# A change to a kernel

A Trainium2 kernel in Tile. Each change is traced through the code before it is run; then its result is given, and at the end why.

## The inputs

From the reference program:

~~~python
D_MODEL = 2048
BATCH = 1
SEQ = 256
DEPTH = 1
HEAD_DIM = 128
N_HEADS_A = 8
N_HEADS_B = 8
MIX_WIDTH = (N_HEADS_A + N_HEADS_B) * HEAD_DIM
KV_RANK = 256
IDX_HEADS = 16
IDX_DIM = 64
TOPK_MAX = 256
N_BUCKETS = 32
MAX_DISTANCE = 128
D_FF = 5632
CONV_WIDTH = 3
Q_BLOCK = 128
EPS = 1e-6
COL_SIZES = (
    N_HEADS_A * HEAD_DIM,
    KV_RANK,
    IDX_HEADS * IDX_DIM,
    IDX_DIM,
    IDX_HEADS,
    N_HEADS_B * HEAD_DIM,
    N_HEADS_B * HEAD_DIM,
    N_HEADS_B * HEAD_DIM,
    N_HEADS_B,
)
D_IN = sum(COL_SIZES)
kernel_name = 'hymba_dsa_fox_convffn_layer'
_drawn_inputs = setup_inputs
def setup_inputs(seed: int = 0) -> dict:
    key = jax.random.key(seed)
    ks = jax.random.split(key, 15)
    f32 = jnp.float32
    n = lambda k, s: jax.random.normal(k, s, f32)
    return {
        'x': n(ks[0], (BATCH, SEQ, D_MODEL)),
        'w_in': n(ks[1], (DEPTH, D_MODEL, D_IN)) * D_MODEL ** -0.5,
        'kv_norm_g': 1.0 + 0.02 * n(ks[2], (DEPTH, KV_RANK)),
        'w_uk': n(ks[3], (DEPTH, N_HEADS_A, HEAD_DIM, KV_RANK)) * KV_RANK ** -0.5,
        'w_uv': n(ks[4], (DEPTH, N_HEADS_A, KV_RANK, HEAD_DIM)) * KV_RANK ** -0.5,
        't5_table': 0.5 * n(ks[5], (N_BUCKETS, N_HEADS_A)),
        'fgate_b': 3.0 + 0.1 * n(ks[6], (DEPTH, N_HEADS_B)),
        'w_o': n(ks[7], (DEPTH, MIX_WIDTH, D_MODEL)) * MIX_WIDTH ** -0.5,
        'norm1_g': 1.0 + 0.02 * n(ks[8], (DEPTH, D_MODEL)),
        'norm2_g': 1.0 + 0.02 * n(ks[9], (DEPTH, D_MODEL)),
        'w_up': n(ks[10], (DEPTH, D_MODEL, 2 * D_FF)) * D_MODEL ** -0.5,
        'conv_w': 0.5 * n(ks[11], (DEPTH, CONV_WIDTH, 2 * D_FF)),
        'conv_b': 0.02 * n(ks[12], (DEPTH, 2 * D_FF)),
        'w_down': n(ks[13], (DEPTH, D_FF, D_MODEL)) * D_FF ** -0.5,
        'final_g': 1.0 + 0.02 * n(ks[14], (D_MODEL,)),
    }
def setup_inputs(seed=0):
    import zlib
    import numpy as np
    out = dict(_drawn_inputs(seed))
    spreads = {}
    factors = {'kv_norm_g': 8.0, 'fgate_b': 35.696, 'norm2_g': 4.828, 'conv_b': 4.455, 'final_g': 7.749}
    for name, (base, spread) in spreads.items():
        noise = np.random.default_rng([zlib.crc32(name.encode()), seed]).standard_normal(out[name].shape)
        drawn = base * np.exp(spread * noise) if base else spread * noise
        out[name] = __import__('jax').numpy.asarray(drawn.astype(out[name].dtype))
    for name, factor in factors.items():
        out[name] = (out[name] * factor).astype(out[name].dtype)
    return out
~~~

## The kernel

This version passes the check below. Lines that stand in the diff are not repeated here, as marked.

~~~python
import math
from contextlib import ExitStack
import numpy as np
import concourse.bass as bass
import concourse.tile as tile
from concourse import mybir
from concourse._compat import with_exitstack
from concourse.masks import make_identity
F32 = mybir.dt.float32
F32R = mybir.dt.float32r
AF = mybir.ActivationFunctionType
ALU = mybir.AluOpType
T = 256
DM = 2048
KT = DM // 128
FF = 5632
FT = FF // 128
EPS = 1e-6
BIG = 1e30
HEADS = 8
# ... lines 21 to 26 stand in the diff
          out: bass.AP):
    nc = tc.nc
    pe, act, dve, pool = nc.tensor, nc.scalar, nc.vector, nc.gpsimd
    PSUM = bass.MemoryType.PSUM
    const = ctx.enter_context(tc.tile_pool(name="const", bufs=1))
    wpool = ctx.enter_context(tc.tile_pool(name="weights", bufs=3))
    tmp = ctx.enter_context(tc.tile_pool(name="tmp", bufs=2))
    psa = ctx.enter_context(tc.tile_pool(name="psa", bufs=3, space=PSUM))
    psb = ctx.enter_context(tc.tile_pool(name="psb", bufs=5, space=PSUM))
    dram = ctx.enter_context(tc.tile_pool(name="dram", bufs=1, space=bass.MemoryType.DRAM))
# ... lines 37 to 51 stand in the diff
            dve.tensor_sub(l, src, f32(h))
# ... lines 53 to 112 stand in the diff
        ps = psb.tile([128, 512], F32, name="att")
        for tt in range(2):
# ... lines 115 to 121 stand in the diff
        with ExitStack() as actx:
# ... lines 123 to 160 stand in the diff
            nc.scalar.dma_start(f32(kx)[64:128, :, 1], f32(kx)[0:64, :, 0])
# ... lines 162 to 215 stand in the diff
                    dv = d[:, :2 * nk].rearrange("p (a k) -> p a k", a=2)
                    ts = slice(tt * 128, tt * 128 + 128)
# ... lines 218 to 224 stand in the diff
                        w = tm[:, tt, 64 + 2 * i + a:65 + 2 * i + a]
                        r = rl[:, a * nk:a * nk + nk]
                        if i == 0 and a == 0:
# ... lines 228 to 256 stand in the diff
                for tt in range(2):
                    ts = slice(tt * 128, tt * 128 + 128)
                    o = lg[:, tt * T:tt * T + T]
                    pe.matmul(o, q[:, 0, ts], k[:, 0], start=True, stop=False)
                    pe.matmul(o, q[:, 0, ts], k[:, 1], start=False, stop=False)
                    pe.matmul(o, q[:, 1, ts], k[:, 0], start=False, stop=True)
                p = ap2.tile([128, 384], F32, name="p")
                st = ap2.tile([128, 8], F32, name="st")
                for i, (o, n, w) in enumerate(((256, 256, 0), (0, 128, 256))):
                    pv = p[:, w:w + n]
                    dve.tensor_tensor_reduce(out=pv, in0=lg[:, o:o + n], in1=comb[:, w:w + n], op0=ALU.add,
                                             op1=ALU.min, scale=-1.0, scalar=3e38, accum_out=st[:, i:i + 1])
                    act.activation(pv, pv, AF.Exp, bias=st[:, i:i + 1], scale=-1.0,
                                   accum_out=st[:, 2 + i:3 + i])
# ... lines 271 to 282 stand in the diff
                    for a, b in ((0, ph), (0, pl_), (1, ph)):
                        pe.matmul(o[:, :T], v[:, a, kt, col:col + 128], b[:, w:w + 256],
# ... lines 285 to 290 stand in the diff
                for half in range(2):
                    for q_, (wh, wl) in enumerate(load(win[nxt + half], 2048)):
                        for j in range(4):
                            k = half * 8 + q_ * 4 + j
                            c = slice(j * 256, j * 256 + 256)
                            for tt in range(2):
                                ts = slice(tt * 128, tt * 128 + 128)
                                a = accs[tt][:, 0]
# ... lines 299 to 317 stand in the diff
                    pe.matmul(nk[:, :T], sel, nhl[:, 1], start=False, stop=True)
                    cb = ap2.tile([128, 384], F32, name="comb")
                    for tt, w, n in ((1, 0, 256), (0, 256, 128)):
# ... lines 321 to 398 stand in the diff
                    dve.scalar_tensor_tensor(c, u[:, j:j + T], vt[:, CW + 3 * f + j:CW + 3 * f + j + 1], c,
                                             op0=ALU.mult, op1=ALU.add)
                cs.append(c)
# ... lines 402 to 417 stand in the diff
    nf = np.maximum(n, 1).astype(np.float32)
    large = ex + (np.log(nf / np.float32(ex)) / np.float32(math.log(MAXD / ex))
                  * np.float32(NB - ex)).astype(np.int32)
    return np.where(n < ex, n, np.minimum(large, NB - 1))
def _layout(i):
    f = lambda n: np.asarray(i[n])
    asc = np.ascontiguousarray
    def tiles(w, n):
        k, c = w.shape
        return asc(w.reshape(k // 128, 128, c // n, n).transpose(2, 1, 0, 3).reshape(c // n, 128, k // 128 * n))
    def cols(v):
        return v.reshape(-1, 128).T
    w = f("w_in")[0]
    cut = np.cumsum([1024, 256, 1024, 64, 16, 1024, 1024, 1024])
    aq, akv, aiq, aik, aiw, bq, bk, bv, bf = np.split(w, cut, axis=1)
    misc = np.zeros((DM, 128), np.float32)
# ... lines 434 to 440 stand in the diff
    win = asc(np.concatenate(parts))
    uk = f("w_uk")[0].reshape(4, 2, 128, 2, 128).transpose(0, 4, 3, 1, 2)
    uv = f("w_uv")[0].reshape(4, 2, 2, 128, 128).transpose(0, 3, 2, 1, 4)
    wkv = asc(np.stack([uk, uv], axis=2).reshape(4, 128, 1024))
    wo = f("w_o")[0]
    wo = tiles(np.concatenate([wo[1024:], wo[:1024]]), 128)
    def pairs(a):
        s = a.shape[:-1]
        return np.swapaxes(a.reshape(s + (2, FT, 128)), -3, -2).reshape(s + (2 * FF,))
    wup = tiles(pairs(f("w_up")[0]), 128)
    wdn = tiles(f("w_down")[0], 128)
    vec = np.zeros((128, NVEC), np.float32)
    vec[:, G1:G1 + 16], vec[:, G2:G2 + 16], vec[:, GF:GF + 16] = (
        cols(f("norm1_g")[0]), cols(f("norm2_g")[0]), cols(f("final_g")))
    vec[:, KVG:KVG + 2] = cols(f("kv_norm_g")[0])
    vec[96:104, FB] = f("fgate_b")[0]
    vec[:, CW:CW + 264] = pairs(f("conv_w")[0]).reshape(3, 88, 128).transpose(2, 1, 0).reshape(128, 264)
    vec[:, CB:CB + 88] = cols(pairs(f("conv_b")[0]))
    dist = np.maximum(255 - np.arange(384), 0)
    onehot = (np.arange(NB)[:, None] == _bucket(dist)[None]).astype(np.float32)
    xT = asc(f("x")[0].T.reshape(KT, 128, T).transpose(1, 0, 2))
    return {"xT": xT, "vec": vec, "onehot": onehot, "table": asc(f("t5_table")), "win": win, "wkv": wkv,
            "wo": wo, "wup": wup, "wdn": wdn}
def kernel(**inputs):
    import concourse.bacc as _bacc
    import concourse.tile as _tile
    from concourse.bass_utils import run_bass_kernel_spmd as _run
    arrays = _layout(inputs)
    nc = _bacc.Bacc("TRN2", target_bir_lowering=False, num_devices=1)
    args = [nc.dram_tensor(n, a.shape, mybir.dt.from_np(a.dtype), kind="ExternalInput").ap()
            for n, a in arrays.items()]
    args.append(nc.dram_tensor("out", (128, KT, T), F32, kind="ExternalOutput").ap())
    with _tile.TileContext(nc) as tc:
        layer(tc, *args)
    r = _run(nc, [arrays], core_ids=[0])
    got = r.results[0]["out"]
    return np.ascontiguousarray(got.transpose(2, 1, 0).reshape(1, T, DM))
~~~

## The check

Each version is built for the chip and then run in the instruction-level simulator with its race detector on. The run must end, and the outputs must be finite and agree with the reference within bounds. A version can fail by a data race, a semaphore race, a deadlock, NaN or inf, wrong values, a read of memory that it has not written, or a refusal by the build. The simulator fills memory that was never written with NaN and refuses most reads of bytes that still belong to an earlier tile. Tile gives a tile its slot at its first write; tiles of one tag take their slots in the order in which the code first writes them, while other ready work may be reordered; a deadlock over slots is found when the kernel is built.

## Change 1, to the kernel above

~~~diff
--- before.py
+++ after.py
@@ -21,6 +21,9 @@
 NB, MAXD = 32, 128
 G1, G2, GF, KVG, FB, CW, CB = 0, 16, 32, 48, 50, 51, 51 + 264
 NVEC = CB + 88
+NG = CW
+WB = 4
+L_QK, L_SM, L_TP = 2600, 3200, 1900
 @with_exitstack
 def layer(ctx: ExitStack, tc: tile.TileContext, xT: bass.AP, vec: bass.AP, onehot: bass.AP,
           table: bass.AP, win: bass.AP, wkv: bass.AP, wo: bass.AP, wup: bass.AP, wdn: bass.AP,
@@ -37,15 +40,12 @@
     def f32(ap):
         return ap.bitcast(F32)
     vt = const.tile([128, NVEC], F32, name="vt")
-    nc.scalar.dma_start(vt, vec)
+    nc.scalar.dma_start(vt[:, :NG], vec[:, :NG])
     x_sb = const.tile([128, KT, T], F32, name="x_sb")
-    for c in range(4):
-        nc.sync.dma_start(x_sb[:, 4 * c:4 * c + 4], xT[:, 4 * c:4 * c + 4])
     xg = const.tile([128, KT, 2, T], F32R, name="xg")
     ident = const.tile([128, 128], F32, name="ident")
-    make_identity(nc, ident)
     ones = const.tile([128, 2], F32, name="ones")
-    dve.memset(ones, 1.0)
+    mhalf = const.tile([128, 2], F32, name="mhalf")
     def split(h, l, src, scale=None):
         if scale is None:
             act.activation(h, src, AF.Copy)
@@ -53,60 +53,82 @@
         else:
             act.activation(h, src, AF.Copy, scale=scale)
             dve.scalar_tensor_tensor(l, src, scale, f32(h), op0=ALU.mult, op1=ALU.subtract)
+    clock = [0.0]
+    queue = []
+    def step(job):
+        try:
+            job[0] = clock[0] + next(job[1])
+        except StopIteration:
+            queue.remove(job)
+    def tick(ns):
+        clock[0] += ns
+        for job in list(queue):
+            if job in queue and job[0] <= clock[0]:
+                step(job)
+    def later(gen, lag):
+        job = [clock[0] + lag, gen]
+        queue.append(job)
+        return job
+    def finish(*jobs):
+        for job in jobs or list(queue):
+            while job in queue:
+                step(job)
+    def halves(raw, n):
+        for o in range(0, n, 1024):
+            m = min(1024, n - o)
+            wh = wpool.tile([128, 1024], F32R, name="wh", bufs=WB)
+            wl = wpool.tile([128, 1024], F32R, name="wl", bufs=WB)
+            split(wh[:, :m], wl[:, :m], raw[:, o:o + m])
+            yield wh, wl
     def load(src, n):
         raw = wpool.tile([128, 2048], F32, name="raw")
         nc.sync.dma_start(raw[:, :n], src)
-        parts = []
-        for o in range(0, n, 1024):
-            m = min(1024, n - o)
-            wh = wpool.tile([128, 1024], F32R, name="wh")
-            wl = wpool.tile([128, 1024], F32R, name="wl")
-            split(wh[:, :m], wl[:, :m], raw[:, o:o + m])
-            parts.append((wh, wl))
-        return parts
+        return list(halves(raw, n))
+    def mac(acc, wh, wl, r, first, last):
+        pe.matmul(acc, wh, r, start=first, stop=False, skip_group_check=True)
+        pe.matmul(acc[:, 0], wl, r[:, 0], start=False, stop=last, skip_group_check=True)
+    def evict(acc):
+        t = tmp.tile([128, T], F32, name="ev_t")
+        act.activation(t, acc[:, 1], AF.Copy)
+        return acc[:, 0], t
     def proj(srcs, rhs):
         acc = psa.tile([128, 2, T], F32, name="acc")
         n = sum(s.shape[-1] for s in srcs) // 128
         k = 0
         for s in srcs:
             for wh, wl in load(s, s.shape[-1]):
-                for j in range(8):
-                    if k == n:
-                        break
-                    r = rhs(k)
+                for j in range(min(8, n - k)):
                     c = slice(j * 128, j * 128 + 128)
-                    pe.matmul(acc, wh[:, c], r, start=(k == 0), stop=False, skip_group_check=True)
-                    pe.matmul(acc[:, 0], wl[:, c], r[:, 0], start=False, stop=(k == n - 1),
-                              skip_group_check=True)
+                    mac(acc, wh[:, c], wl[:, c], rhs(k), k == 0, k == n - 1)
                     k += 1
-        t = tmp.tile([128, T], F32, name="ev_t")
-        act.activation(t, acc[:, 1], AF.Copy)
-        return acc[:, 0], t
+                    tick(325)
+        return evict(acc)
     def xrhs(k):
         return xg[:, k]
-    def proj_in(i, scale=None):
-        a, t = proj([win[i]], xrhs)
+    def scaled(ev, scale=None):
+        a, t = ev
         u = tmp.tile([128, T], F32, name="ev_u", bufs=3)
         dve.tensor_add(u, a, t)
         if scale is not None:
             pool.tensor_mul(u, u, scale)
         return u
-    def token_scale(sqsum, width):
+    def proj_in(i, scale=None):
+        return scaled(proj([win[i]], xrhs), scale)
+    def token_scale(sqsums, width):
         ps = psb.tile([128, 512], F32, name="att")
         for tt in range(2):
-            pe.matmul(ps[:, tt:tt + 1], sqsum[:, tt * 128:tt * 128 + 128], ones[:, 0:1],
-                      start=True, stop=True)
+            for n, q in enumerate(sqsums):
+                pe.matmul(ps[:, tt:tt + 1], q[:, tt * 128:tt * 128 + 128], ones[:, 0:1],
+                          start=(n == 0), stop=(n == len(sqsums) - 1))
         v = tmp.tile([128, 2], F32, name="ts_v")
         dve.tensor_scalar(v, ps[:, 0:2], 1.0 / width, EPS, op0=ALU.mult, op1=ALU.add)
-        s = tmp.tile([128, 2], F32, name="ts_s")
-        act.activation(s, v, AF.Sqrt)
         r = tmp.tile([128, 2], F32, name="ts_r")
-        dve.reciprocal(r, s)
+        pool.tensor_tensor(r, v, mhalf, op=ALU.pow)
         e = tmp.tile([128, 2], F32, name="ts_e")
         dve.tensor_mul(e, r, r)
         dve.tensor_mul(e, e, v)
         dve.tensor_scalar(e, e, -0.5, 1.5, op0=ALU.mult, op1=ALU.add)
-        r2 = tmp.tile([128, 2], F32, name="ts_r2", bufs=2)
+        r2 = tmp.tile([128, 2], F32, name="ts_r2")
         dve.tensor_mul(r2, r, e)
         return r2
     def along_free(r):
@@ -115,7 +137,6 @@
             pe.matmul(ps[:, tt * 128:tt * 128 + 128], r[:, tt:tt + 1].to_broadcast([128, 128]), ident,
                       start=True, stop=True)
         return ps[:, :T]
-    mix = None
     with ExitStack() as mctx:
         mixp = mctx.enter_context(tc.tile_pool(name="mixp", bufs=1))
         mix = mixp.tile([128, 16, 2, T], F32R, name="mix")
@@ -123,38 +144,75 @@
             ap1 = actx.enter_context(tc.tile_pool(name="ap1", bufs=1))
             ap2 = actx.enter_context(tc.tile_pool(name="ap2", bufs=2))
             sq = ap1.tile([128, T], F32, name="sqsum")
+            rs1 = ap1.tile([128, 2], F32, name="rs1")
+            rb = ap1.tile([128, T], F32, name="rb")
+            rbq = ap1.tile([128, T], F32, name="rbq")
+            def squares(c):
+                s4 = ap1.tile([128, 4, T], F32, name="s4", tag="e0")
+                act.activation(s4, x_sb[:, 4 * c:4 * c + 4], AF.Square)
+                p4 = sq if c == 0 else tmp.tile([128, T], F32, name="p4", bufs=1)
+                dve.tensor_reduce(p4, s4.rearrange("p k t -> p t k"), axis=mybir.AxisListType.X, op=ALU.add)
+                if c:
+                    pool.tensor_add(sq, sq, p4)
+            def norm1():
+                yield 700
+                dve.tensor_copy(rs1, token_scale([sq], DM))
+                yield 1600
+                ps = along_free(rs1)
+                act.activation(rb, ps, AF.Copy)
+                act.activation(rbq, ps, AF.Copy, scale=128.0 ** -0.5)
+            accs = [psa.tile([128, 2, T], F32, name="acc") for _ in range(3)]
+            accs.append(psb.tile([128, 2, T], F32, name="att"))
+            evs = []
             for c in range(4):
-                for k in range(4 * c, 4 * c + 4):
-                    split(xg[:, k, 0], xg[:, k, 1], x_sb[:, k], vt[:, G1 + k:G1 + k + 1])
-                s4 = ap2.tile([128, 4, T], F32, name="s4", tag="early", bufs=1)
-                act.activation(s4, x_sb[:, 4 * c:4 * c + 4], AF.Square)
+                raw = wpool.tile([128, 2048], F32, name="raw")
                 if c == 0:
-                    dve.tensor_reduce(sq, s4.rearrange("p k t -> p t k"), axis=mybir.AxisListType.X, op=ALU.add)
+                    for n in range(2):
+                        nc.sync.dma_start(x_sb[:, 2 * n:2 * n + 2], xT[:, 2 * n:2 * n + 2])
+                        nc.sync.dma_start(raw[:, n * 1024:n * 1024 + 1024], win[0][:, n * 1024:n * 1024 + 1024])
+                    nc.sync.dma_start(vt[:, NG:], vec[:, NG:])
+                    make_identity(nc, ident)
+                    dve.memset(ones, 1.0)
+                    dve.memset(mhalf, -0.5)
                 else:
-                    p4 = tmp.tile([128, T], F32, name="p4")
-                    dve.tensor_reduce(p4, s4.rearrange("p k t -> p t k"), axis=mybir.AxisListType.X, op=ALU.add)
-                    pool.tensor_add(sq, sq, p4)
-            r1 = token_scale(sq, DM)
-            rs1 = ap1.tile([128, 2], F32, name="rs1")
-            dve.tensor_copy(rs1, r1)
-            rb_ps = along_free(rs1)
-            rb = ap1.tile([128, T], F32, name="rb")
-            act.activation(rb, rb_ps, AF.Copy)
-            rbq = ap1.tile([128, T], F32, name="rbq")
-            act.activation(rbq, rb_ps, AF.Copy, scale=128.0 ** -0.5)
+                    nc.sync.dma_start(x_sb[:, 4 * c:4 * c + 4], xT[:, 4 * c:4 * c + 4])
+                    nc.sync.dma_start(raw, win[c])
+                parts = []
+                for n, p in enumerate(halves(raw, 2048)):
+                    for k in (4 * c + 2 * n, 4 * c + 2 * n + 1):
+                        split(xg[:, k, 0], xg[:, k, 1], x_sb[:, k], vt[:, G1 + k:G1 + k + 1])
+                    parts.append(p)
+                order = [(j, f) for j in range(4) for f in range(4)]
+                if c == 3:
+                    order = [(j, f) for f in range(4) for j in range(4)]
+                    squares(3)
+                    later(norm1(), 1300)
+                for j, f in order:
+                    wh, wl = parts[j // 2]
+                    w = slice((j % 2 * 4 + f) * 128, (j % 2 * 4 + f) * 128 + 128)
+                    mac(accs[f], wh[:, w], wl[:, w], xg[:, 4 * c + j], c + j == 0, c + j == 6)
+                    tick(325)
+                    if c == 3 and j == 3:
+                        evs.append(evict(accs[f]))
+                if c < 3:
+                    squares(c)
+            finish()
             identr = ap1.tile([128, 128], F32R, name="identr")
             act.activation(identr, ident, AF.Copy)
-            oh = ap2.tile([NB, 384], F32, name="oh", tag="p")
-            nc.scalar.dma_start(oh, onehot)
-            tb = ap2.tile([NB, HEADS], F32, name="tb", tag="st")
-            nc.scalar.dma_start(tb, table)
-            ps = psb.tile([128, 512], F32, name="att")
-            pe.matmul(ps[:HEADS, :384], tb, oh, start=True, stop=True)
-            td = ap2.tile([HEADS, 384], F32, name="td", tag="p")
-            act.activation(td, ps[:HEADS, :384], AF.Copy)
             tdd = dram.tile([HEADS, 128, 384], F32, name="tdd")
-            nc.scalar.dma_start(tdd[0:HEADS], td[:, None, :].to_broadcast([HEADS, 128, 384]))
-            s = proj_in(0, rb)
+            def t5():
+                oh = ap2.tile([NB, 384], F32, name="oh", tag="p")
+                nc.scalar.dma_start(oh, onehot)
+                tb = ap2.tile([NB, HEADS], F32, name="tb", tag="st")
+                nc.scalar.dma_start(tb, table)
+                yield 20000
+                ps = psb.tile([128, 512], F32, name="att")
+                pe.matmul(ps[:HEADS, :384], tb, oh, start=True, stop=True)
+                td = ap2.tile([HEADS, 384], F32, name="td", tag="p")
+                act.activation(td, ps[:HEADS, :384], AF.Copy)
+                nc.scalar.dma_start(tdd[0:HEADS], td[:, None, :].to_broadcast([HEADS, 128, 384]))
+            later(t5(), 0)
+            s = scaled(evs[0], rb)
             kx = ap1.tile([128, 2, 2, T], F32R, name="kx")
             pool.memset(f32(kx), 0.0)
             split(kx[0:64, 0, 0], kx[0:64, 1, 0], s[0:64])
@@ -162,54 +220,58 @@
             sm = ap1.tile([128, T], F32, name="sm")
             dve.memset(sm, 0.0)
             dve.scalar_tensor_tensor(sm[64:80], s[64:80], 1.0 / 32.0, rb[64:80], op0=ALU.mult, op1=ALU.mult)
-            G = slice(96, 104)
-            gw = ap2.tile([128, 5, T], F32, name="gw", tag="early", bufs=1)
-            z, ab, y, y2, pl = (gw[G, n] for n in range(5))
-            e = ab
-            dve.tensor_scalar(z, s[G], vt[G, FB:FB + 1], None, op0=ALU.add)
-            dve.tensor_scalar(y, z, -1.0, None, op0=ALU.mult)
-            dve.tensor_tensor(ab, z, y, op=ALU.min)
-            act.activation(e, ab, AF.Exp)
-            dve.tensor_scalar(y2, e, 2.0, None, op0=ALU.add)
-            dve.reciprocal(y, y2)
-            dve.tensor_mul(y, y, e)
-            dve.tensor_mul(y2, y, y)
-            dve.tensor_scalar(pl, y2, 2.0 / 17, 2.0 / 15, op0=ALU.mult, op1=ALU.add)
-            for n in (13, 11, 9, 7, 5, 3, 1):
-                dve.tensor_mul(pl, pl, y2)
-                dve.tensor_scalar(pl, pl, 2.0 / n, None, op0=ALU.add)
-            dve.tensor_mul(pl, pl, y)
-            dve.tensor_scalar(z, z, -1.0, 0.0, op0=ALU.mult, op1=ALU.max)
-            dve.tensor_add(pl, pl, z)
-            dve.memset(ab, 1.0)
-            dve.tensor_tensor_scan(sm[G], ab, pl, 0.0, ALU.mult, ALU.add)
+            tm = ap1.tile([128, 2, 128], F32, name="tm")
             nhl = ap1.tile([128, 2, T], F32R, name="nhl")
-            split(nhl[:, 0], nhl[:, 1], sm)
-            ps = psb.tile([128, 512], F32, name="att")
-            for tt in range(2):
-                pe.transpose(ps[:, tt * 128:tt * 128 + 128], sm[:, tt * 128:tt * 128 + 128], ident)
-            tm = ap1.tile([128, 2, 128], F32, name="tm")
-            act.activation(tm, ps[:, :256], AF.Copy)
-            av = ap1.tile([128, 2, T], F32, name="av")
-            csq = ap1.tile([128, T], F32, name="csq")
-            for rt in range(2):
-                u = proj_in(1 + rt)
-                dve.tensor_mul(av[:, rt], u, rb)
-                q2 = tmp.tile([128, T], F32, name="p4")
-                act.activation(q2 if rt else csq, av[:, rt], AF.Square)
-                if rt:
-                    pool.tensor_add(csq, csq, q2)
-            rc = along_free(token_scale(csq, 256))
+            def gates():
+                G = slice(96, 104)
+                gw = ap1.tile([128, 5, T], F32, name="gw", tag="e0")
+                z, ab, y, y2, pl = (gw[G, n] for n in range(5))
+                e = ab
+                dve.tensor_scalar(z, s[G], vt[G, FB:FB + 1], None, op0=ALU.add)
+                dve.tensor_scalar(y, z, -1.0, None, op0=ALU.mult)
+                dve.tensor_tensor(ab, z, y, op=ALU.min)
+                act.activation(e, ab, AF.Exp)
+                dve.tensor_scalar(y2, e, 2.0, None, op0=ALU.add)
+                dve.reciprocal(y, y2)
+                dve.tensor_mul(y, y, e)
+                dve.tensor_mul(y2, y, y)
+                dve.tensor_scalar(pl, y2, 2.0 / 17, 2.0 / 15, op0=ALU.mult, op1=ALU.add)
+                for n in (13, 11, 9, 7, 5, 3, 1):
+                    dve.tensor_mul(pl, pl, y2)
+                    dve.tensor_scalar(pl, pl, 2.0 / n, None, op0=ALU.add)
+                dve.tensor_mul(pl, pl, y)
+                dve.tensor_scalar(z, z, -1.0, 0.0, op0=ALU.mult, op1=ALU.max)
+                dve.tensor_add(pl, pl, z)
+                dve.memset(ab, 1.0)
+                dve.tensor_tensor_scan(sm[G], ab, pl, 0.0, ALU.mult, ALU.add)
+                split(nhl[:, 0], nhl[:, 1], sm)
+                yield 12000
+                ps = psb.tile([128, 512], F32, name="att")
+                for tt in range(2):
+                    pe.transpose(ps[:, tt * 128:tt * 128 + 128], sm[:, tt * 128:tt * 128 + 128], ident)
+                act.activation(tm, ps[:, :256], AF.Copy)
+            later(gates(), 0)
+            av = ap1.tile([128, 4, T], F32, name="av", tag="e1")
+            csq = [av[:, 2 + rt] for rt in range(2)]
             cT = ap1.tile([128, 2, 2, T], F32R, name="cT")
             for rt in range(2):
-                dve.scalar_tensor_tensor(av[:, rt], av[:, rt], vt[:, KVG + rt:KVG + rt + 1], rc,
-                                         op0=ALU.mult, op1=ALU.mult)
-                split(cT[:, rt, 0], cT[:, rt, 1], av[:, rt])
+                dve.tensor_mul(av[:, rt], scaled(evs[1 + rt]), rb)
+                act.activation(csq[rt], av[:, rt], AF.Square)
+            def latent():
+                r = token_scale(csq, 256)
+                yield 1700
+                rc = along_free(r)
+                for rt in range(2):
+                    dve.scalar_tensor_tensor(av[:, rt], av[:, rt], vt[:, KVG + rt:KVG + rt + 1], rc,
+                                             op0=ALU.mult, op1=ALU.mult)
+                    split(cT[:, rt, 0], cT[:, rt, 1], av[:, rt])
+            later(latent(), 4000)
             sc = ap1.tile([128, 384], F32, name="sc")
-            for i in range(8):
-                u = proj_in(3 + i)
-                qi = ap2.tile([128, 2, T], F32R, name="qk", bufs=4)
-                split(qi[:, 0], qi[:, 1], u)
+            def causal(t, fill):
+                v = t[:, 128:384].rearrange("p (b j) -> p b j", b=2)
+                pool.affine_select(v, v, pattern=[[0, 2], [-1, 128]], compare_op=ALU.is_ge, fill=fill,
+                                   base=0, channel_multiplier=1)
+            def dots(i, qi):
                 for tt in (1, 0):
                     nk = 128 + 128 * tt
                     d = psb.tile([128, 512], F32, name="att")
@@ -218,7 +280,7 @@
                     pe.matmul(dv, qi[:, 0, ts], kx[:, 0, :, :nk], start=True, stop=False)
                     pe.matmul(dv, qi[:, 0, ts], kx[:, 1, :, :nk], start=False, stop=False)
                     pe.matmul(dv, qi[:, 1, ts], kx[:, 0, :, :nk], start=False, stop=True)
-                    rl = ap2.tile([128, 512], F32, name="rl")
+                    rl = ap2.tile([128, 512], F32, name="rl", tag="kk", bufs=4)
                     act.activation(rl[:, :2 * nk], d[:, :2 * nk], AF.Relu)
                     o = sc[:, 0:256] if tt else sc[:, 256:384]
                     for a in range(2):
@@ -228,29 +290,35 @@
                             dve.tensor_scalar(o, r, w, None, op0=ALU.mult)
                         else:
                             dve.scalar_tensor_tensor(o, r, w, o, op0=ALU.mult, op1=ALU.add)
-            def causal(t, fill):
-                v = t[:, 128:384].rearrange("p (b j) -> p b j", b=2)
-                pool.affine_select(v, v, pattern=[[0, 2], [-1, 128]], compare_op=ALU.is_ge, fill=fill,
-                                   base=0, channel_multiplier=1)
-            causal(sc, -3e38)
+                yield 0
+                if i == 7:
+                    causal(sc, -3e38)
+                    later(topk(), 1500)
             wk = ap1.tile([128, 384], F32, name="wk")
             m8 = ap1.tile([128, 16], F32, name="m8")
-            for r in range(8):
-                for tt in (1, 0):
-                    c = slice(0, 256) if tt else slice(256, 384)
-                    src = wk if r else sc
-                    dve.max(m8[:, tt * 8:tt * 8 + 8], src[:, c])
-                    dve.match_replace(wk[:, c], m8[:, tt * 8:tt * 8 + 8], src[:, c], -3e38)
             mb = ap1.tile([128, 384], F32, name="mb")
-            dve.tensor_tensor(mb, wk, sc, op=ALU.is_equal)
-            dve.tensor_scalar(mb, mb, -BIG, None, op0=ALU.mult)
+            def topk():
+                for r in range(8):
+                    for tt in (1, 0):
+                        c = slice(0, 256) if tt else slice(256, 384)
+                        src = wk if r else sc
+                        dve.max(m8[:, tt * 8:tt * 8 + 8], src[:, c])
+                        dve.match_replace(wk[:, c], m8[:, tt * 8:tt * 8 + 8], src[:, c], -3e38)
+                    yield 2500
+                dve.tensor_tensor(mb, wk, sc, op=ALU.is_equal)
+                dve.tensor_scalar(mb, mb, -BIG, None, op0=ALU.mult)
+            def query(i, u):
+                qi = ap2.tile([128, 2, T], F32R, name="qk", bufs=4)
+                split(qi[:, 0], qi[:, 1], u)
+                return qi
+            later(dots(0, query(0, scaled(evs[3]))), 16000)
+            for i in range(1, 8):
+                later(dots(i, query(i, proj_in(3 + i))), 2600)
             pts = []
             for n in range(2):
-                h = ap1.tile([128, 512], F32R, name=f"pth{n}")
-                l = ap1.tile([128, 512], F32R, name=f"ptl{n}")
-                pool.memset(f32(h)[:, :128], 0.0)
-                pool.memset(f32(l)[:, :128], 0.0)
-                pts.append((h, l))
+                hl = ap1.tile([128, 2, 512], F32R, name=f"pt{n}", tag=f"e{n}")
+                pool.memset(f32(hl)[:, :, :128], 0.0)
+                pts.append((hl[:, 0], hl[:, 1]))
             count = [0]
             def head(q, k, comb, v, col, slot):
                 lg = psb.tile([128, 512], F32, name="att")
@@ -271,12 +339,14 @@
                 dve.reciprocal(st[:, 4:6], st[:, 2:4])
                 dve.tensor_scalar(p[:, 0:256], p[:, 0:256], st[:, 4:5], None, op0=ALU.mult)
                 dve.tensor_scalar(p[:, 256:384], p[:, 256:384], st[:, 5:6], None, op0=ALU.mult)
+                yield L_SM
                 tp = psb.tile([128, 512], F32, name="att")
                 for dst, s_ in ((128, 128), (256, 256), (384, 0)):
                     pe.transpose(tp[:, dst:dst + 128], p[:, s_:s_ + 128], ident)
                 ph, pl_ = pts[count[0] % 2]
                 count[0] += 1
                 split(ph[:, 128:], pl_[:, 128:], tp[:, 128:])
+                yield L_TP
                 o = psb.tile([128, 512], F32, name="att")
                 n = 0
                 for kt, w in ((0, 256), (1, 0)):
@@ -285,6 +355,36 @@
                                   start=(n == 0), stop=(n == 5))
                         n += 1
                 split(mix[:, slot, 0], mix[:, slot, 1], o[:, :T])
+            kva = {}
+            def keys_values(pr):
+                (wh, wl), = load(wkv[pr], 1024)
+                wh, wl = (w.rearrange("p (a m c) -> p a m c", a=2, m=2) for w in (wh, wl))
+                yield 3000
+                ks = []
+                for hh in range(2):
+                    c = slice(hh * 128, hh * 128 + 128)
+                    o = psb.tile([128, 512], F32, name="att")
+                    n = 0
+                    for rt in range(2):
+                        for w, b in ((wh, 0), (wh, 1), (wl, 0)):
+                            pe.matmul(o[:, :T], w[:, 0, rt, c], cT[:, rt, b], start=(n == 0), stop=(n == 5))
+                            n += 1
+                    t = ap2.tile([128, 2, T], F32R, name="kk", tag="kk", bufs=4)
+                    split(t[:, 0], t[:, 1], o[:, :T])
+                    ks.append(t)
+                    yield 1000
+                o = psb.tile([128, 512], F32, name="att")
+                for tt in range(2):
+                    ts = slice(tt * 128, tt * 128 + 128)
+                    n = 0
+                    for rt in range(2):
+                        for w, b in ((wh, 0), (wh, 1), (wl, 0)):
+                            pe.matmul(o[:, tt * T:tt * T + T], cT[:, rt, b, ts], w[:, 1, rt, :],
+                                      start=(n == 0), stop=(n == 5))
+                            n += 1
+                v = ap2.tile([128, 2, 2, 256], F32R, name="v")
+                split(v[:, 0], v[:, 1], o.rearrange("p (a c) -> p a c", a=2))
+                kva[pr] = (ks, v)
             nxt = 11
             for pr in range(4):
                 accs = [psa.tile([128, 2, T], F32, name="acc") for _ in range(2)]
@@ -299,19 +399,13 @@
                                 pe.matmul(a, xg[:, k, 0, ts], wh[:, c], start=(k == 0), stop=False)
                                 pe.matmul(a, xg[:, k, 0, ts], wl[:, c], start=False, stop=False)
                                 pe.matmul(a, xg[:, k, 1, ts], wh[:, c], start=False, stop=(k == KT - 1))
+                            tick(650)
                 nxt += 2
                 v = ap2.tile([128, 2, 2, 256], F32R, name="v")
                 for tt in range(2):
                     split(v[:, 0, tt], v[:, 1, tt], accs[tt][:, 0], rs1[:, tt:tt + 1])
                 for hh in range(2):
                     h = 2 * pr + hh
-                    qk = []
-                    for scale in (rbq, rb):
-                        u = proj_in(nxt, scale)
-                        nxt += 1
-                        t = ap2.tile([128, 2, T], F32R, name="qk", bufs=4)
-                        split(t[:, 0], t[:, 1], u)
-                        qk.append(t)
                     nk = psb.tile([128, 512], F32, name="att")
                     sel = identr[:, 96 + h:97 + h].to_broadcast([128, 128])
                     pe.matmul(nk[:, :T], sel, nhl[:, 0], start=True, stop=False)
@@ -321,78 +415,81 @@
                         dve.tensor_scalar(cb[:, w:w + n], nk[:, :n], tm[:, tt, 96 + h:97 + h], None,
                                           op0=ALU.subtract)
                     causal(cb, -BIG)
-                    head(qk[0], qk[1], cb, v, hh * 128, h)
+                    qk = []
+                    for scale in (rbq, rb):
+                        qk.append(query(None, proj_in(nxt, scale)))
+                        nxt += 1
+                    later(head(qk[0], qk[1], cb, v, hh * 128, h), L_QK)
+                    if h == 7:
+                        later(keys_values(0), 0)
+            jobs = []
             for pr in range(4):
-                (wh, wl), = load(wkv[pr], 1024)
-                wh, wl = (w.rearrange("p (a m c) -> p a m c", a=2, m=2) for w in (wh, wl))
-                ks = []
-                for hh in range(2):
-                    c = slice(hh * 128, hh * 128 + 128)
-                    o = psb.tile([128, 512], F32, name="att")
-                    n = 0
-                    for rt in range(2):
-                        for w, b in ((wh, 0), (wh, 1), (wl, 0)):
-                            pe.matmul(o[:, :T], w[:, 0, rt, c], cT[:, rt, b], start=(n == 0), stop=(n == 5))
-                            n += 1
-                    t = ap2.tile([128, 2, T], F32R, name="kk", bufs=3)
-                    split(t[:, 0], t[:, 1], o[:, :T])
-                    ks.append(t)
-                o = psb.tile([128, 512], F32, name="att")
-                for tt in range(2):
-                    ts = slice(tt * 128, tt * 128 + 128)
-                    n = 0
-                    for rt in range(2):
-                        for w, b in ((wh, 0), (wh, 1), (wl, 0)):
-                            pe.matmul(o[:, tt * T:tt * T + T], cT[:, rt, b, ts], w[:, 1, rt, :],
-                                      start=(n == 0), stop=(n == 5))
-                            n += 1
-                v = ap2.tile([128, 2, 2, 256], F32R, name="v")
-                split(v[:, 0], v[:, 1], o.rearrange("p (a c) -> p a c", a=2))
+                finish(*[j for j in queue if j[1].gi_code is keys_values.__code__])
+                ks, v = kva[pr]
+                if pr < 3:
+                    later(keys_values(pr + 1), 3000)
                 for hh in range(2):
                     h = 2 * pr + hh
                     cb = ap2.tile([128, 384], F32, name="comb")
                     for w, n, j in ((0, 256, 0), (256, 128, 128)):
                         nc.scalar.dma_start(cb[:, w:w + n], bass.AP(
-                            tensor=tdd.tensor, offset=tdd.offset + h * 128 * 384 + 127 + j, ap=[[383, 128], [1, n]]))
+                            tensor=tdd.tensor, offset=tdd.offset + h * 128 * 384 + 127 + j,
+                            ap=[[383, 128], [1, n]]))
                     pool.tensor_add(cb, cb, mb)
-                    u = proj_in(nxt, rbq)
+                    q = query(None, proj_in(nxt, rbq))
                     nxt += 1
-                    t = ap2.tile([128, 2, T], F32R, name="qk", bufs=4)
-                    split(t[:, 0], t[:, 1], u)
-                    head(t, ks[hh], cb, v, hh * 128, 8 + h)
+                    jobs.append(later(head(q, ks[hh], cb, v, hh * 128, 8 + h), L_QK))
+            wo_accs = [psa.tile([128, 2, T], F32, name="acc") for _ in range(2)]
+            last = []
+            for o in range(2):
+                for n, (wh, wl) in enumerate(load(wo[o], 2048)):
+                    for j in range(8):
+                        k, c = 8 * n + j, slice(j * 128, j * 128 + 128)
+                        if k >= 13:
+                            finish(*[b for b in jobs[:k - 8]])
+                        if k < 15:
+                            mac(wo_accs[o], wh[:, c], wl[:, c], mix[:, k], k == 0, False)
+                            tick(325)
+                last.append((wh[:, 896:], wl[:, 896:]))
+            finish()
+            wo_evs = []
+            for o in range(2):
+                mac(wo_accs[o], *last[o], mix[:, 15], False, True)
+                wo_evs.append(evict(wo_accs[o]))
         ssq = const.tile([128, T], F32, name="ssq")
-        def residual(o, a, t, first):
-            u = tmp.tile([128, T], F32, name="ev_u", bufs=3)
-            dve.tensor_add(u, a, t)
+        def residual(o, ev, first):
+            u = scaled(ev)
             x = x_sb[:, o]
             dve.tensor_add(x, x, u)
-            q = tmp.tile([128, T], F32, name="p4")
+            q = tmp.tile([128, T], F32, name="p4", bufs=1)
             act.activation(ssq if first else q, x, AF.Square)
             if not first:
                 pool.tensor_add(ssq, ssq, q)
         for o in range(16):
-            a, t = proj([wo[o]], lambda k: mix[:, k])
-            residual(o, a, t, o == 0)
+            residual(o, wo_evs[o] if o < 2 else proj([wo[o]], lambda k: mix[:, k]), o == 0)
             split(xg[:, o, 0], xg[:, o, 1], x_sb[:, o], vt[:, G2 + o:G2 + o + 1])
     with ExitStack() as fctx:
         fp = fctx.enter_context(tc.tile_pool(name="fp", bufs=1))
         fw = fctx.enter_context(tc.tile_pool(name="fw", bufs=2))
         rb2 = fp.tile([128, T], F32, name="rb2")
-        act.activation(rb2, along_free(token_scale(ssq, DM)), AF.Copy)
+        def norm2():
+            r = token_scale([ssq], DM)
+            yield 1600
+            act.activation(rb2, along_free(r), AF.Copy)
+        job = later(norm2(), 2600)
         g = fp.tile([128, FT, 2, T], F32R, name="g")
-        us = [fp.tile([128, T + 2], F32, name=f"us{n}") for n in range(4)]
+        us = [fp.tile([128, T + 2], F32, name=f"us{n}") for n in range(2)]
         for u in us:
             pool.memset(u[:, 0:2], 0.0)
         for i in range(FT):
             cs = []
             for b in range(2):
                 f = 2 * i + b
-                a, t = proj([wup[f]], xrhs)
-                u = us[f % 4]
-                s = tmp.tile([128, T], F32, name="ev_u", bufs=3)
-                dve.tensor_add(s, a, t)
-                pool.tensor_mul(u[:, 2:], s, rb2)
-                c = fw.tile([128, T], F32, name=f"conv{b}")
+                ev = proj([wup[f]], xrhs)
+                finish(job)
+                u = us[f % 2]
+                pool.tensor_mul(u[:, 2:], scaled(ev), rb2)
+                c = fw.tile([128, T], F32, name=f"conv{b}", bufs=2 - b)
                 act.activation(c, u[:, 2:], AF.Identity, scale=vt[:, CW + 3 * f + 2:CW + 3 * f + 3],
                                bias=vt[:, CB + f:CB + f + 1])
                 for j in (1, 0):
@@ -402,16 +499,29 @@
             act.activation(cs[0], cs[0], AF.Silu)
             pool.tensor_mul(cs[1], cs[0], cs[1])
             split(g[:, i, 0], g[:, i, 1], cs[1])
-        for o in range(16):
-            a, t = proj([wdn[o][:, 0:2048], wdn[o][:, 2048:4096], wdn[o][:, 4096:5632]], lambda k: g[:, k])
-            residual(o, a, t, o == 0)
-        rb3 = fp.tile([128, T], F32, name="rb3")
-        act.activation(rb3, along_free(token_scale(ssq, DM)), AF.Copy)
-        for o in range(16):
-            dve.scalar_tensor_tensor(x_sb[:, o], x_sb[:, o], vt[:, GF + o:GF + o + 1], rb3,
-                                     op0=ALU.mult, op1=ALU.mult)
-            if o % 4 == 3:
-                nc.sync.dma_start(out[:, o - 3:o + 1], x_sb[:, o - 3:o + 1])
+        for o in range(15):
+            residual(o, proj([wdn[o][:, c:min(c + 2048, FF)] for c in (0, 2048, 4096)], lambda k: g[:, k]), o == 0)
+            dve.tensor_scalar(x_sb[:, o], x_sb[:, o], vt[:, GF + o:GF + o + 1], None, op0=ALU.mult)
+        acc = psa.tile([128, 2, T], F32, name="acc")[:, 0]
+        k = 0
+        for c in (0, 2048, 4096):
+            n = min(2048, FF - c)
+            for wh, wl in load(wdn[15][:, c:c + n], n):
+                for j in range(min(8, FT - k)):
+                    w = slice(j * 128, j * 128 + 128)
+                    pe.matmul(acc, wh[:, w], g[:, k, 0], start=(k == 0), stop=False)
+                    pe.matmul(acc, wh[:, w], g[:, k, 1], start=False, stop=False)
+                    pe.matmul(acc, wl[:, w], g[:, k, 0], start=False, stop=(k == FT - 1))
+                    k += 1
+        x = x_sb[:, 15]
+        dve.tensor_add(x, acc, x)
+        q = tmp.tile([128, T], F32, name="p4", bufs=1)
+        act.activation(q, x, AF.Square)
+        rb3 = along_free(token_scale([ssq, q], DM))
+        dve.tensor_scalar(x, x, vt[:, GF + 15:GF + 16], None, op0=ALU.mult)
+        for a, b in ((0, 1), (1, 2), (2, 4), (4, 8), (8, 12), (12, 16)):
+            dve.tensor_tensor(x_sb[:, a:b], rb3[:, None, :].to_broadcast([128, b - a, T]), x_sb[:, a:b], op=ALU.mult)
+            nc.sync.dma_start(out[:, a:b], x_sb[:, a:b])
 def _bucket(n):
     n = np.asarray(n)
     ex = NB // 2
@@ -434,7 +544,10 @@
     misc[:, 0:64], misc[:, 64:80], misc[:, 96:104] = aik, aiw, bf
     bqt, bkt = tiles(bq, 128), tiles(bk, 128)
     bvt = tiles(bv, 256).reshape(4, 128, 2, 2048).transpose(0, 2, 1, 3)
-    parts = [tiles(misc, 128), tiles(akv, 128), tiles(aiq, 128)]
+    aiqt = tiles(aiq, 128)
+    first = np.concatenate([tiles(misc, 128), tiles(akv, 128), aiqt[:1]])
+    first = first.reshape(4, 128, 4, 4, 128).transpose(2, 1, 3, 0, 4).reshape(4, 128, 2048)
+    parts = [first, aiqt[1:]]
     for p in range(4):
         parts += [bvt[p], bqt[2 * p:2 * p + 1], bkt[2 * p:2 * p + 1], bqt[2 * p + 1:2 * p + 2], bkt[2 * p + 1:2 * p + 2]]
     parts.append(tiles(aq, 128))
~~~

### Trace

1. The hunks, in order.
 - Constants NG=51, WB=4, L_*.
 - `vt` DMA is split at NG. The `x_sb` load, `make_identity` and the `ones` memset move, and `mhalf` is new.
 - A trace-time clock appears: `tick`, `later`, `finish`. `halves`/`load`/`mac`/`evict`/`proj` are refactored; wh/wl get 4 bufs.
 - `token_scale` takes a list and uses a Pool `pow`.
 - Norm1 and the first four projections are fused: 3 psa accs plus one psb acc.
 - `t5`, `gates`, `latent`, `dots`, `topk`, `head` and `keys_values` become generators. Tags e0, e1 and kk are shared.
 - The wo projections of outputs 0 and 1 overlap the last heads; the FFN norm is delayed.
 - The final projection, norm and stores are rewritten. The host packs `win[0..3]` anew.

2. First loads. `split(... vt[:, G1 + k:G1 + k + 1])` reads columns 0..15, inside `vt[:, :NG]`. FB=50 is also below 51. CW=51 upward comes from `vt[:, NG:]`, issued at c=0 and read only in the FFN. `mhalf` is set by `dve.memset(mhalf, -0.5)` at c=0, before norm1 at c=3. Closed.

3. Host packing. `first` has shape (4 f,128,4 c,4 j,128), transposed by (2,1,3,0,4) to (c, p, j, f, col). The kernel reads half j//2 at `(j % 2 * 4 + f) * 128`, which is j*512+f*128 overall. This agrees. `win[c]` for c=0..3 plus `aiqt[1:]` (7 rows) gives 11, so `proj_in(3 + i)` for i=1..7 reads win[4..10] and `nxt = 11` holds. Closed.

4. First accumulation. start is `c + j == 0` and stop is `c + j == 6`, only at c=3, j=3. At c=3 the order is f-major, so each acc ends in turn. The four accs are in separate banks: `[128, 2, T]` fp32 is 2 KiB. The first matmul covers all 512 columns with start, and the wl matmul then adds on bits already set. This matches the PSUM page of the Trainium skill: `first_mm` clears the bank's bits and later matmuls add. Closed.

5. Do four `ev_t` tiles in 2 slots lock? Evict 2 waits for the add of `scaled(evs[0])`, which stands later in the code. That add needs only evict 0, its acc and a free `ev_u` slot, so DVE can run it ahead. Evict 3 waits likewise for the add of evs[1]. Even if `ev_u` #3 takes the slot of `s`, whose last reader is `gates`, `gates` needs `s`, `vt` and tag e0 (free after the s4 tiles), none of which waits on `ev_u` #3. No cycle is visible.

6. Clock trace after `finish()`. Call the clock 0 at `later(t5(), 0)`. No tick occurs until the first `proj_in` of the query loop. The queue then holds:
 - t5, due 0;
 - gates, due 0;
 - latent, due 4000;
 - dots(0), due 16000.
 Each proj has n = 2048/128 = 16 trips of `tick(325)`, hence 5200 per proj.

7. Gates. The first tick (325) runs it up to `yield 12000`, so its next due time is 12325. The first multiple of 325 at or above that is 12350. Only that second part contains `act.activation(tm, ps[:, :256], AF.Copy)`. The diff removes the old early write of `tm`, so this is the only writer.

8. Query i=1. `later(dots(i, query(i, proj_in(3 + i))), 2600)` evaluates the projection first: clock 5200. dots(1) is due at 7800. During the projection for i=2 the clock goes 5525, 5850, ..., 7800 (the eighth trip). At 7800 `tick` walks the queue: `if job in queue and job[0] <= clock[0]`. gates (12325) and dots(0) (16000) are not due, and dots(1) is.

9. Is any of dots(1) held back? Its body has no yield before `yield 0`, which stands after both tt loops. So at 7800 it emits everything: d matmuls, Relu into `rl`, then `w = tm[:, tt, 64 + 2 * i + a:...]`. As i=1, `if i == 0 and a == 0` is false and it emits `dve.scalar_tensor_tensor(o, r, w, o, op0=ALU.mult, op1=ALU.add)`.
 - `w` lies in `tm`, for which no write has been emitted; the write comes at 12350.
 - `o` lies in `sc`, for which no write has been emitted either; its initialiser is dots(0), at 16000.
 Could Tile order the `tm` write ahead? Dependencies follow the traced order, so a read traced before the write gets at most a write-after-read edge, which keeps it in front. Both operands are memory nobody wrote.

10. Middle and last trips. dots(2) is due at 10400+2600=13000: `tm` now exists, but `sc` still has no initialiser. At clock 15600 query 3 ends, so dots(3) is due at 18200. dots(0) runs at the first tick at or above 16000, 16250. It overwrites `o` at a=0 with `dve.tensor_scalar(o, r, w, None, op0=ALU.mult)`, dropping the terms of dots(1) and dots(2). So even if the unwritten bytes were harmless, two index pairs (four of the sixteen index heads) would be missing from the top-k scores. Does a `finish` force dots(0) first? The only one before is `finish()` ahead of `identr`, when dots(0) is not yet queued. The suspicion follows through to failure.

11. Latent. It is due at 4000, runs at 4225, and its second step comes by 6175. The `pt1` memset on tag e1 comes after 7 projections (36400), so all uses of `av` precede it. The gw part of gates likewise precedes `pt0` on e0. Closed.

12. wo overlap. `finish(*[b for b in jobs[:k - 8]])` at k=13 covers jobs 0..4, while mix[13] is written by job 5. Is job 5 done? It was queued two projections (10400) before job 7, and the clock is 13*325=4225 past job 7, so its age is 14625. Its lags 2600+3200+1900 are 7700 plus rounding. It is finished. At k=14, job 6 has age 5200+4550=9750, also finished. mix[15] is used only after `finish()`. Closed.

13. keys_values holds one wh/wl pair over yields 3000, 1000, 1000, about 5550 on the clock. One projection loads two pairs, the next brings two more, and 4 bufs exist. The fourth later tile waits for a slot, at worst the kv slot, but the PE macs on the third tile and the kv matmuls do not need the fourth. No cycle shown.

14. Tail. `ssq` over o=0..14 plus `q` for 15 go in by `token_scale([ssq, q], DM)`. The earlier `x_sb` is multiplied by GF after its square is taken in `residual`, and x 15 likewise. The order is sound. For legality of the Pool `pow`, the Trainium skill does not say; its operands `v`, `mhalf` and `r` are in SBUF.

15. Weighing. The certain fault is step 9: at trace clock 7800 dots(1) reads `tm` and `sc` before any instruction writes either, on every schedule, because generator order is fixed at build. The lost score terms of step 10 come behind it. The simulator's unwritten memory is NaN, and the first thing met is the read itself. Forecast: a read of never-written memory; NaN is the nearest alternative description.

Verdict before the run: it reads memory that it has not written, or goes out of bounds (chance of passing: 3 in 100).

### Result

The version read memory that it had not written, or went out of bounds.

~~~text
RuntimeError: Attempt to read data for sbuf tensor sc_381 (id: 62) accessed memory that's uninitialized
~~~

## Trying a fix

Step 9 found this fault: `sc_381` is the `sc` that dots(1) reads as `o` at clock 7800, before dots(0) initialises it. A repair that keeps dots(0) as the initialiser must trace dots(0) and the `tm` write first. Equal lags of 16000 supply both and keep the deferral.

~~~diff
--- before.py
+++ after.py
@@ -314,5 +314,5 @@
             later(dots(0, query(0, scaled(evs[3]))), 16000)
             for i in range(1, 8):
-                later(dots(i, query(i, proj_in(3 + i))), 2600)
+                later(dots(i, query(i, proj_in(3 + i))), 16000)
             pts = []
             for n in range(2):
~~~

`tm` is written at 12350, dots(0) runs at 16250, dots(1) is due at 21200, and later ones follow 5200 apart. The four `qk` slots suffice: tile i+4 is traced 20800 after tile i, whose dots is due after 16000. dots(7) is due at 52400 and top-k ends long before `mb` is read. No other clock moves. A later hidden fault, in slots or values, is the main remaining risk. Chance of passing: 85 in 100.

The patched version passed the check.

The run confirms that `dots(0)` at 16250, after `tm`, serves every later trip; the patched version was not run on a chip. The patch cures the order of initialiser and accumulations. It gives up the short 2600 lag of seven dots jobs, not their deferral. "No other clock moves" is false: `later(topk(), 1500)` stands in dots(7), so top-k moves later too.

## Why change 1 failed

The code gives the deciding rule: due times fix the traced order, and a read traced before its write stays before it. Earlier, a plain loop ran i=0 first, after the `tm` write, and so protected these lines. By the code a chip would be harmed too, because `dots(0)` would overwrite the terms of `dots(1)` and `dots(2)` (not run).

The trace in hindsight. Steps 8 and 9 decided it, and the recount agrees with their clocks. Step 13 is false in "about 5550 on the clock": with ticks of 325 the lags 3000, 1000 and 1000 round up to 3250, 1300 and 1300, so the pair of `keys_values(1)` to `keys_values(3)` is held for 5850. `keys_values(0)` is queued after the last tick of its loop and drained at once by `finish`, so its pair is held for no time on the clock. Nothing in the conclusion of step 13 changes.

The read of unwritten `tm` in step 9 stands by the code, but the message names only `sc`; why that one is reported first is not shown. The patched version has neither that fault nor the lost terms of step 10. Its pass also settles, for the simulator, the doubts over `ev_t` slots, the Pool `pow`, the `wo` overlap and the weight slots.

To carry over. When a loop whose first trip initialises an accumulator becomes jobs with separate lags, compute when every part of every job is traced: the first part is due at queue time plus lag, a part after a `yield` at the clock of the part before it plus the yielded lag, and a `finish` may trace either sooner. Then check that the initialising part is traced before every accumulation, and that the writer of each operand is traced before the part that reads it.
